# A change to a kernel

A Trainium2 kernel in raw Bass. Each change is traced through the code before it is run; then its result is given, and at the end why.

## The inputs

From the reference program:

~~~python
D_MODEL = 1024
BATCH = 1
SEQ = 256
DEPTH = 1
N_MEM = 256
EPS = 1e-6
S5_WIDTH = D_MODEL // 2
S5_GROUP = 16
S5_GROUPS = S5_WIDTH // S5_GROUP
S5_STATE = 64
DT_MIN = 1e-3
DT_MAX = 1e-1
M_WIDTH = D_MODEL // 2
M_HEADS = 4
M_HEAD_DIM = M_WIDTH // M_HEADS
M_CONV = 4
M_CHUNK = 128
X_HEADS = 4
X_HEAD_DIM = D_MODEL // X_HEADS
D_FF = ((8 * D_MODEL // 3 + 255) // 256) * 256
FFN_CONV = 3
IN_WIDTHS = (S5_WIDTH, M_WIDTH, M_WIDTH, M_WIDTH, M_WIDTH, M_HEADS, M_HEADS, 2 * D_MODEL)
IN_WIDTH = sum(IN_WIDTHS)
DEPTH_2 = 2
Q_BLOCK = 128
LN_EPS = 1e-5
RMS_EPS = 1e-5
N_BUCKETS = 32
MAX_DISTANCE = 2048
N_BIAS_COLS = 16
A_HEADS = 4
A_QK = 64
A_V = 128
B_PAIRS = ((128, 1), (512, 4), (2048, 16))
B_HEADS = 4
B_DIM = 64
C_HEADS = 8
C_KV_GROUPS = 2
C_DIM = 64
CMP_LEN = 32
CMP_STRIDE = 16
CMP_HIDDEN = 256
SLC_BLOCK = 64
SLC_TOP_N = 16
SLC_Q_CHUNK = 32
WIN_SIZE = 512
D_HEADS = 8
D_Q_LORA = 384
D_KV_LORA = 256
D_NOPE = 64
D_ROPE = 32
D_V = 64
ROPE_THETA = 10000.0
CONV_W = 3
def setup_inputs(seed=0):
    out = dict(first_inputs(seed))
    for name, value in second_inputs(seed + 1).items():
        if name != "x":
            out[name + "_2"] = value
    return out
def setup_inputs(seed=0):
    import zlib
    import numpy as np
    out = dict(_drawn_inputs(seed))
    spreads = {}
    factors = {'s5_lam_re': 64.0,
     's5_lam_im': 41.72,
     's5_b_re': 60.504,
     's5_b_im': 59.528,
     's5_c_re': 58.384,
     's5_c_im': 59.496,
     's5_log_dt': 43.184,
     's5_b_glu': 8.0,
     'm_conv_b': 8.0,
     'm_b_i': 8.0,
     'm_norm_g': 4.997,
     'b_gate': 8.0,
     'x_norm_g': 8.0,
     'mem_norm_g': 8.0,
     'f_norm_g': 3.629,
     'f_conv_b': 7.372,
     'ev_lambda_2': 3.395,
     'ev_subln_2': 8.0,
     'od_cmp_pe_2': 8.0,
     'od_q_norm_2': 8.0,
     'od_kv_norm_2': 8.0,
     'ffn_conv_b_2': 8.0}
    for name, (base, spread) in spreads.items():
        noise = np.random.default_rng([zlib.crc32(name.encode()), seed]).standard_normal(out[name].shape)
        drawn = base * np.exp(spread * noise) if base else spread * noise
        out[name] = jnp.asarray(drawn.astype(out[name].dtype))
    for name, factor in factors.items():
        out[name] = (out[name] * factor).astype(out[name].dtype)
    return out
~~~

## The kernel

This version passes the check below. Parts that the changes do not touch are left out, as marked.

~~~python
import math
from contextlib import ExitStack, contextmanager
import concourse.bass as bass
from concourse import mybir
F32 = mybir.dt.float32
F32R = mybir.dt.float32r
BF16 = mybir.dt.bfloat16
I32 = mybir.dt.int32
ACT = mybir.ActivationFunctionType
ALU = mybir.AluOpType
AX = mybir.AxisListType
P = 128
SEQ, D, NT, KD = 256, 1024, 2, 8
H4, DH = 4, 128
S5N = 16
# ... lines 16 to 18 left out
RING = 6
RAW = 3
SLOT = 2048
NEG = -1.0e30
RMS_EPS_1, RMS_EPS_2, LN_EPS = 1e-6, 1e-5, 1e-5
ALPHA = 4.0 ** 0.25
LAM_INIT = 0.8 - 0.6 * math.exp(0.0)
NCMP = 15
NCLS = 21
REV = 383
C_ID, C_FLIP, C_TRI, C_ONE, C_MASK, C_HALF, C_ROPE, C_END = 0, 128, 256, 384, 512, 640, 642, 706
VECS = [
# ... lines 31 to 33 left out
    [("s5_lam_re", 16), ("s5_lam_im", 16), ("od_cmp_pe_2", 32), ("f_conv_b", 44)],
    [("f_conv_w01", 88)],
# ... lines 36 to 41 stand in the diff
        self.sem, self.base, self.off = nc_sem, 0, 0
    @property
    def val(self):
        return self.base + self.off
    def add(self, n=1):
        self.off += n
        return self.val
# ... lines 49 to 54 left out
        tok = (count.sem, count.add())
# ... lines 56 to 60 left out
        tok = (self.sem, self.add())
# ... lines 62 to 64 left out
def need(eng, *toks):
    for t in toks:
        if t is not None:
            (eng.eng if isinstance(eng, Engine) else eng).wait_ge(t[0], t[1])
# ... lines 69 to 81 left out
class Kernel:
    def __init__(self, nc, ins, out):
        self.nc, self.I, self.out = nc, ins, out
# ... lines 85 to 89 left out
    def setup(self):
        nc = self.nc
        self.PE = Engine(nc.tensor, self.sem("s_pe"), False)
        self.A = Engine(nc.scalar, self.sem("s_act"), True)
        self.V = Engine(nc.vector, self.sem("s_dve"), True)
        self.G = Engine(nc.gpsimd, self.sem("s_pool"), True)
        self.s_out = Count(self.sem("s_out"))
        self.wfill = [Count(self.sem(f"s_fill{i}")) for i in range(RING)]
        self.wdone = Count(self.sem("s_wdone"))
        self.rows_fill = [Count(self.sem(f"s_rows{i}")) for i in range(2)]
        self.slot = 0
        self.X = self.sb("X", [P, NT, D])[:, :, :]
        self.hT = self.sb("hT", [P, KD, SEQ])[:, :, :]
        self.rowsb = self.sb("rowsb", [P, 2, D])
        self.cst = self.sb("cst", [P, C_END])
# ... lines 105 to 112 left out
        self.ps = self.ctx.enter_context(nc.psum_tensor("ps", [P, 8, 512], F32))
        self.bank_free = [[] for _ in range(8)]
        self.unit_bank = 0
        self.ident = self.cst[:, C_ID:C_ID + P]
# ... lines 117 to 119 left out
    def sm(self, n):
        a = self.small[:, self.smalls:self.smalls + n]
        self.smalls += n
        assert self.smalls <= 1024
        return a
    def place(self, at, *dims):
        n = math.prod(dims)
        assert at + n <= self.arena_cols, (at, n)
        a = self.ar[:, at:at + n]
        names = "abcd"[:len(dims)]
        if len(dims) == 1:
            return a
        return a.rearrange(f"p ({' '.join(names)}) -> p {' '.join(names)}", **dict(zip(names[1:], dims[1:])))
    def col(self, name, i):
        for b, vs in enumerate(VECS):
            r = 0
            for n, k in vs:
                if n == name:
                    return self.vecT[:, b, bass.ds(r + i, 1)] if not isinstance(i, int) else self.vecT[:, b, r + i:r + i + 1]
                r += k
        raise KeyError(name)
    def cols(self, name, n):
        for b, vs in enumerate(VECS):
            r = 0
            for m, k in vs:
                if m == name:
                    return self.vecT[:, b, r:r + n]
# ... lines 147 to 154 stand in the diff
        self.wh = self.sb("w_high", [P, 2, SLOT], F32R)
        self.wl = self.sb("w_low", [P, 2, SLOT], F32R)
        self.hTr = self.sb("hT_parts", [P, 2, KD, SEQ], F32R)[:, :, :, :]
        self.gTr = self.sb("gT_parts", [P, 2, 2, 2, SEQ], F32R)
        self.arena_cols = 26624
        self.ar = self.sb("arena_late", [P, self.arena_cols])
        self.raw_fill = [Count(self.sem(f"s_raw_fill{i}")) for i in range(RAW)]
        self.split = [Count(self.sem(f"s_split{i}")) for i in range(RAW)]
# ... lines 163 to 167 left out
    def fetch(self, entry=None):
        nc, A, V = self.nc, self.A, self.V
        if entry is None:
            if not self.plan:
                return
            entry = self.plan.pop(0)
        dims, parts, split = entry
        r = self.raw_i
        self.raw_i = (r + 1) % RAW
        n = math.prod(dims)
        names = "abcd"[:len(dims)]
        shape = lambda a: a.rearrange(f"p ({' '.join(names)}) -> p {' '.join(names)}", **dict(zip(names[1:], dims[1:])))
        if self.raw_user[r] is not None:
            need(nc.sync, self.raw_user[r])
        elif not isinstance(self.split[r].val, int) or self.split[r].val > 0:
            nc.sync.wait_ge(self.split[r].sem, self.split[r].val)
        for dst, src in parts(shape(self.raw[:, r, 0:n])):
            nc.sync.dma_start(dst, src).then_inc(self.raw_fill[r].sem, 16)
            self.raw_fill[r].add(16)
        fill = (self.raw_fill[r].sem, self.raw_fill[r].val)
        if not split:
            self.fetched.append((r, None, shape(self.raw[:, r, 0:n]), self.raw_fill[r]))
            return
        self.raw_user[r] = None
        s = self.part_i
        self.part_i = 1 - s
        need(A, fill, (self.wdone.sem, self.wdone.val))
        h = n // 2
        for i in range(2):
            c = slice(i * h, (i + 1) * h)
            t = A(nc.scalar.copy(self.wh[:, s, c], self.raw[:, r, c]))
            need(V, t)
            ins = nc.vector.tensor_tensor(self.wl[:, s, c], self.raw[:, r, c], self.wh[:, s, c].bitcast(F32), ALU.subtract)
            V(ins) if i == 0 else V.into(self.split[r], ins)
        self.fetched.append((r, True, (shape(self.wh[:, s, 0:n]), shape(self.wl[:, s, 0:n])), self.split[r]))
    def next_unit(self, entry=None):
        r, split, views, ready = self.fetched.pop(0)
        tok = (ready.sem, ready.val)
# ... lines 206 to 208 left out
    def weight(self, *parts):
        nc, s = self.nc, self.slot
        self.slot = (s + 1) % RING
        if not isinstance(self.wdone.val, int) or self.wdone.val >= RING:
            nc.sync.wait_ge(self.wdone.sem, self.wdone.val - RING + 1)
        for dst, src in parts:
            nc.sync.dma_start(dst, src).then_inc(self.wfill[s].sem, 16)
            self.wfill[s].add(16)
        nc.tensor.wait_ge(self.wfill[s].sem, self.wfill[s].val)
# ... lines 218 to 222 left out
    def unit_done(self, ins):
        ins.then_inc(self.wdone.sem, 1)
        return (self.wdone.sem, self.wdone.add())
    def take_bank(self, b):
        need(self.PE, *self.bank_free[b])
        self.bank_free[b] = []
    def next_bank(self, banks=(4, 5, 6, 7)):
        self.unit_bank = (self.unit_bank + 1) % len(banks)
        return banks[self.unit_bank]
    def project(self, kind, w, c0, xT, evac, k=KD, n=256, banks=(4, 5, 6, 7), src=None, lhs_toks=(), per=None):
        nc = self.nc
        per = per or (SLOT // k if n == 256 else n)
# ... lines 235 to 252 left out
    def project_late(self, kind, xT, evac, n=256, banks=(4, 5, 6, 7), lhs_toks=()):
# ... lines 254 to 257 left out
        per = (views[0] if split else views).shape[2]
# ... lines 259 to 267 left out
        for hh in range(halves):
# ... lines 269 to 271 left out
            for j in range(2):
                for kk in range(k):
                    for q, (w, x) in enumerate(pairs):
                        first, last = kk == 0 and q == 0, kk == k - 1 and q == len(pairs) - 1
# ... lines 276 to 285 left out
    def to(self, dst, eng="V"):
# ... lines 287 to 300 left out
    def rstd(self, ss, n, eps):
        nc = self.nc
        t = self.V(nc.vector.tensor_scalar(ss, ss, 1.0 / n, eps, ALU.mult, ALU.add))
        need(self.A, t)
        t = self.A(nc.scalar.activation(ss, ss, ACT.Sqrt))
        need(self.V, t)
        return self.V(nc.vector.reciprocal(ss, ss))
# ... lines 308 to 314 stand in the diff
            w = min(2, kt - k0)
            for kk in range(w):
                for t in range(NT):
                    mm = nc.tensor.transpose(self.ps[:, b, (2 * kk + t) * P:(2 * kk + t + 1) * P],
                                             src[:, t, (k0 + kk) * P:(k0 + kk + 1) * P], self.ident)
            tok = self.PE(mm)
            if gain is None:
# ... lines 322 to 324 left out
                toks = [t1]
            else:
                for kk in range(w):
                    src_, g = self.ps[:, b, kk * 256:kk * 256 + 256], self.col(gain, k0 + kk)
                    if k0 % 4 == 0:
                        need(self.V, tok)
                        last = self.V(nc.vector.tensor_scalar(dst[:, k0 + kk, :], src_, g, None, ALU.mult))
                    else:
                        need(self.A, tok)
                        last = self.A(nc.scalar.activation(dst[:, k0 + kk, :], src_, ACT.Copy, scale=g))
# ... lines 335 to 343 stand in the diff
            self.take_bank(b)
            for kk in range(2):
                for t in range(NT):
                    mm = nc.tensor.transpose(self.ps[:, b, (2 * kk + t) * P:(2 * kk + t + 1) * P],
                                             src[:, t, (k0 + kk) * P:(k0 + kk + 1) * P], self.ident)
            tok = self.PE(mm)
# ... lines 350 to 355 stand in the diff
                t = V(nc.vector.tensor_tensor(lo, bank, hi.bitcast(F32), ALU.subtract))
            else:
                for kk in range(2):
                    t = A(nc.scalar.activation(hi[:, kk, :], bank[:, kk, :], ACT.Copy, scale=self.col(gain, k0 + kk)))
                need(V, t)
                for kk in range(2):
                    t = V(nc.vector.scalar_tensor_tensor(lo[:, kk, :], bank[:, kk, :], self.col(gain, k0 + kk),
                                                         hi[:, kk, :].bitcast(F32), ALU.mult, ALU.subtract))
# ... lines 364 to 370 stand in the diff
        need(self.V, tok)
# ... lines 372 to 405 stand in the diff
        self.s_mem = self.sem("s_mem")
        self.MEM = self.rowsb[:, :, :]
        nc.sync.dma_start(self.X[:, :, :], I["x"][0].rearrange("(t p) d -> p t d", p=P)).then_inc(self.s_x, 16)
        nc.sync.dma_start(self.cst[:, :], I["cst"]).then_inc(self.s_x, 16)
# ... lines 410 to 412 left out
        flat = {
# ... lines 414 to 418 left out
            "f_conv_w01": I["f_conv_w"][0, 0:2].rearrange("j (m c) -> (j m) c", c=P),
# ... lines 420 to 425 stand in the diff
        n = 0
        self.vec_rows = []
        for b, vs in enumerate(VECS):
            r = 0
            for name, k in vs:
                src = flat[name] if name in flat else I[name][0].rearrange("(m c) -> m c", c=P)
                nc.scalar.dma_start(VR[r:r + k, b, :], src).then_inc(s_vec, 16)
# ... lines 433 to 435 left out
        self.LD = self.place(15360, P)
        ld2 = self.sm(2)
        nc.scalar.dma_start(ld2[0:S5N, :], I["s5_log_dt"][0].rearrange("(n g) -> n g", g=2)).then_inc(s_vec, 16)
# ... lines 439 to 441 left out
        t = self.V(nc.vector.tensor_copy(self.LD[0:S5N, :].rearrange("n (g p) -> n g p", g=2),
                                         bc(ld2[0:S5N, :], 2, [S5N, 2, 64])))
        need(self.PE, (s_vec, n), self.x_tok)
# ... lines 445 to 458 stand in the diff
        self.Bf = [self.place(20480 + i * 512, S5N, 32) for i in range(2)]
        Cn = [self.place(21504 + i * 512, 4, 2, 64) for i in range(2)]
        for b in self.Bf:
            t = self.G(nc.gpsimd.memset(b, 0.0))
# ... lines 463 to 473 left out
        nc, V = self.nc, self.V
# ... lines 475 to 489 left out
        nc, V, PE = self.nc, self.V, self.PE
# ... lines 491 to 514 left out
        for _ in range(2):
# ... lines 516 to 539 left out
        G, g = self.G, nc.gpsimd
# ... lines 541 to 570 left out
        tok = PE(mm)
# ... lines 572 to 585 left out
        tok = PE(mm)
# ... lines 587 to 599 left out
        tok = V(v.scalar_tensor_tensor(t1_, t1_, -1.0, t2, ALU.mult, ALU.subtract))
        self.bank_free[2] = self.bank_free[3] = [tok]
# ... lines 602 to 604 left out
        nc, PE = self.nc, self.PE
# ... lines 606 to 614 left out
    def s5_scan(self, c4, tok):
        nc, V, G = self.nc, self.V, self.G
        v = nc.vector
        W = [self.place(14336 + i * 1024, 4, SEQ) for i in range(6)]
# ... lines 619 to 626 left out
        tok = V(v.tensor_tensor(t1, br, Ti, ALU.mult))
# ... lines 628 to 640 left out
        tok = V(v.tensor_tensor(zr, zr, t1, ALU.subtract))
# ... lines 642 to 647 left out
        nc, V, PE = self.nc, self.V, self.PE
# ... lines 649 to 657 left out
        tok = self.cp_free = PE(mm)
# ... lines 659 to 661 left out
        self.bank_free[b] = [t]
        need(self.A, t)
        return self.A(nc.scalar.activation(yT[:, c4, :], yT[:, c4, :], ACT.Gelu_apprx_tanh))
    def mlstm_gates(self, gif_tok, gif):
        nc, V, A, PE = self.nc, self.V, self.A, self.PE
        v = nc.vector
        bias = self.sm(8)
        s_b = self.sem("s_gate_bias")
        nc.gpsimd.dma_start(bias[:, 0:4], self.I["m_b_i"][0].partition_broadcast(P)).then_inc(s_b, 16)
        nc.gpsimd.dma_start(bias[:, 4:8], self.I["m_b_f"][0].partition_broadcast(P)).then_inc(s_b, 16)
# ... lines 672 to 677 left out
        need(A, (V.sem, V.val))
        A(nc.scalar.activation(e, fx, ACT.Abs))
        A(nc.scalar.activation(e, e, ACT.Exp, scale=-1.0))
# ... lines 681 to 694 left out
        self.bank_free[b] = [t]
# ... lines 696 to 708 left out
        E = self.place(15360, 8, P)
        V(v.tensor_reduce(amax, AR[:, 0:4, :], AX.X, ALU.max))
        t = V(v.tensor_tensor(E, AR, bc(self.cst[:, C_MASK:C_MASK + P], 1, [P, 8, P]), ALU.add))
        self.bank_free[0] = self.bank_free[1] = [t]
# ... lines 713 to 726 left out
        A(nc.scalar.activation(self.em, self.em, ACT.Exp, scale=-1.0))
# ... lines 728 to 730 left out
        self.E = E
        return t
    def mlstm(self, qkp, qk_tok, va, v_tok, o, o_tok, yT):
        nc, V, A, PE = self.nc, self.V, self.A, self.PE
# ... lines 735 to 754 left out
        self.bank_free[2] = [t]
# ... lines 756 to 768 left out
        E = self.E
        S = self.place(14336, 8, P)
# ... lines 771 to 773 left out
        self.bank_free[0] = self.bank_free[1] = [t]
# ... lines 775 to 778 left out
        self.bank_free[4] = self.bank_free[5] = [t2]
# ... lines 780 to 787 left out
        self.bank_free[0] = self.bank_free[1] = [t]
# ... lines 789 to 805 left out
        for g in range(4):
            src = self.ps[:, 4 + g, 0:264].rearrange("p (h d) -> p h d", h=2)[:, :, 0:129]
# ... lines 808 to 810 left out
        for g in range(2):
            n0 = 4 + 2 * g
            src = self.ps[:, g, 0:264].rearrange("p (h d) -> p h d", h=2)[:, :, 0:129]
# ... lines 814 to 816 left out
        den, ss = self.sm(8), self.sm(8)
        need(A, (V.sem, V.val))
# ... lines 819 to 827 left out
        V(v.tensor_tensor(sq, h8, h8, ALU.mult))
        V(v.tensor_reduce(ss, sq, AX.X, ALU.add))
# ... lines 830 to 836 stand in the diff
        sc = [self.place(self.att_at + i * 1024, 1024) for i in range(2)]
        pt = [self.place(self.att_at + 2048 + i * 1024, 1024) for i in range(2)]
        nm, dn = ([self.sm(8) for _ in range(2)] for _ in range(2))
        sc_free, pt_free = [None, None], [None, None]
        for i in range(n + 1):
            if i < n:
                g, p = groups[i], i % 2
                S = self.ps[:, 2 * p:2 * p + 2, :].rearrange("p a n -> p (a n)")
                self.take_bank(2 * p)
                self.take_bank(2 * p + 1)
                need(PE, *g.get("toks", ()))
                for c0, w, lhsTs, rhss in g["qk"]:
                    for kk, (l, r) in enumerate(zip(lhsTs, rhss)):
# ... lines 850 to 855 stand in the diff
                bl = g["blocks"]
                kw = bl[0][1]
                g["pt"] = []
                for b0 in range(0, len(bl), 4):
# ... lines 860 to 862 left out
                    for j in range(m):
                        c0, w = bl[b0 + j]
# ... lines 865 to 871 left out
            if i < n:
# ... lines 873 to 875 left out
                if g["bias"] is not None:
                    for view in g["bias"](S, sc[p]):
                        o_, s_, b_ = view
                        t = V(v.scalar_tensor_tensor(o_, s_, g["scale"], b_, ALU.mult, ALU.add))
                    src, esc = sc[p], 1.0
                else:
                    src, esc = S, g["scale"]
                segs = g["segs"]
                w = segs[0][1]
                tv = V(v.tensor_reduce(nm[p][:, 0:len(segs)], src[:, segs[0][0]:segs[0][0] + w * len(segs)]
                                       .rearrange("p (s w) -> p s w", s=len(segs)), AX.X, ALU.max, negate=True))
                if g.get("clamp"):
                    tv = V(v.tensor_scalar(nm[p][:, 0:len(segs)], nm[p][:, 0:len(segs)], -NEG * 0.1, None, ALU.min))
                if esc != 1.0:
                    tv = V(v.tensor_scalar(nm[p][:, 0:len(segs)], nm[p][:, 0:len(segs)], esc, None, ALU.mult))
                need(A, tv)
                for j, (c0, w) in enumerate(segs):
                    ta = A(nc.scalar.activation(sc[p][:, c0:c0 + w], src[:, c0:c0 + w], ACT.Exp, bias=nm[p][:, j:j + 1],
# ... lines 894 to 899 stand in the diff
                self.take_bank(ob)
                need(PE, *g["pt"])
                for c0, nn, terms in g["pv"]:
                    for kk, (b, r) in enumerate(terms):
                        mm = nc.tensor.matmul(self.ps[:, ob, c0:c0 + nn], pt[p][0:kw, b * P:(b + 1) * P], r,
# ... lines 905 to 911 left out
                need(V, t)
# ... lines 913 to 920 stand in the diff
        self.BTl = self.place(base, NCLS, 256)
        fl = self.place(8192, NCLS, 256)
# ... lines 923 to 925 left out
        s_oh, s_row, s_fl = self.sem("s_oh"), self.sem("s_bias_row"), self.sem("s_flip")
# ... lines 927 to 930 left out
        nc.scalar.dma_start(oh[0:33, :, :], self.I["oh"]).then_inc(s_oh, 16)
        rb = self.I["rel_bias_2"]
        n = 32
        nc.scalar.dma_start(tb[0:32, 0:8], rb[:, 0:8]).then_inc(s_oh, 16)
        nc.scalar.dma_start(tb[0:32, 9:21], rb[:, 4:16]).then_inc(s_oh, 16)
        need(PE, (s_oh, 48))
        cls = ((0, 9), (9, 4), (13, 4), (17, 4))
        for c, (c0, w) in enumerate(cls):
# ... lines 939 to 942 left out
        for c, (c0, w) in enumerate(cls):
# ... lines 944 to 948 left out
        for c, (c0, w) in enumerate(cls):
            nc.sync.dma_start(scr[c0:c0 + w, :], rows[0:w, c, :]).then_inc(s_row, 16)
        need(nc.sync, (s_row, 64))
        for h in range(NCLS):
            if h < 9:
                row = h
            else:
# ... lines 956 to 976 stand in the diff
    def ffn(self, at, w_up, w_down, hT_tok, cols, kind, residual):
        nc, V, A, PE = self.nc, self.V, self.A, self.PE
        v = nc.vector
        down = w_down.rearrange("(k p) n -> p k n", p=P)
        y = [[self.place(at + 1024 * p + 512 * j, 2, SEQ) for j in range(2)] for p in range(2)]
# ... lines 982 to 993 left out
        def unit_before():
            return (self.wdone.sem, self.wdone.val)
        def up(p, j, following):
            _, _, (wh, wl) = self.next_unit(following)
            free, b = self.up_free[2 * p + j], 4 + 2 * p + j
            if not isinstance(free.val, int) or free.val:
                need(PE, (free.sem, free.val))
# ... lines 1001 to 1006 left out
        def conv(i, p, j, done):
            b, free, g = 4 + 2 * p + j, self.up_free[2 * p + j], self.g_done[p]
            need(A, done)
            if not isinstance(g.val, int) or g.val:
                need(A, (g.sem, g.val))
            for m in range(2):
                ta = A(nc.scalar.activation(y[p][j][:, m, :], self.ps[:, b, m * 256:m * 256 + 256], ACT.Identity,
                                            bias=cols("b", halves[j], i * 2 + m), scale=cols(2, halves[j], i * 2 + m)))
            need(V, ta)
            for m in range(2):
                for d, tap in ((1, 1), (2, 0)):
                    ins = v.scalar_tensor_tensor(y[p][j][:, m, d:SEQ], self.ps[:, b, m * 256:m * 256 + 256 - d],
                                                 cols(tap, halves[j], i * 2 + m), y[p][j][:, m, d:SEQ], ALU.mult, ALU.add)
                    tv = V.into(free, ins) if m == 1 and d == 2 else V(ins)
# ... lines 1021 to 1024 left out
        def gate(p, gelu_tok, b_done):
# ... lines 1026 to 1028 left out
            ins = v.tensor_tensor(g32[p], y[p][0], other, ALU.mult)
# ... lines 1030 to 1032 left out
        def down_step(p, following, last=False):
            _, _, (wh, wl) = self.next_unit(following)
            g = self.g_done[p]
            need(PE, (g.sem, g.val))
# ... lines 1037 to 1078 left out
        down_step(1, entry_d(i))
        conv_b(i, 0, b_done)
# ... lines 1081 to 1087 stand in the diff
        for b in range(8):
            self.bank_free[b] = [t]
        return t
    def block1(self):
        nc, I, V, A, PE, G = self.nc, self.I, self.V, self.A, self.PE, self.G
        v = nc.vector
        X, hT = self.X, self.hT
# ... lines 1095 to 1106 left out
        W = self.place(16384, NT, D)
# ... lines 1108 to 1111 left out
        h_toks = self.transpose_all(W, hT, t, gain="mix_norm_g")
# ... lines 1113 to 1118 left out
        u_tok = (A.sem, A.val)
# ... lines 1120 to 1125 left out
        for c in range(2):
            dst = va[:, :, 2 * c:2 * c + 2, 0:P]
# ... lines 1128 to 1167 left out
        p_tok = (A.sem, A.val)
# ... lines 1169 to 1174 left out
        all_a = (A.sem, A.val)
# ... lines 1176 to 1207 left out
            self.project("F", I["w_br_m"][0], u * 512, yM, br_m(u), k=4, lhs_toks=ym_toks)
        for c in range(4):
# ... lines 1210 to 1219 stand in the diff
        for c in range(4):
            self.project_late("F", self.hparts, self.to(qT[:, 2 * c:2 * c + 2, :]), lhs_toks=h_toks)
        qt = (V.sem, V.val)
        groups = []
        for t in range(NT):
# ... lines 1225 to 1227 left out
            for hp in range(2):
                groups.append(dict(
                    toks=[qt, all_a], scale=1 / 16, bias=None,
                    qk=[(j * 256, 256, [qT[:, 2 * (2 * hp + j) + k, t * P:(t + 1) * P] for k in range(2)],
                         [kX[:, 2 * (2 * hp + j) + k, :] for k in range(2)]) for j in range(2)],
                    segs=[(0, 256), (256, 256)], blocks=[(b * P, P) for b in range(4)],
# ... lines 1234 to 1241 stand in the diff
        W, scr = self.place(4096, NT, D), self.place(6144, D)
        t = self.rms_rows(X, W, scr, D, RMS_EPS_1, self.x_done)
        h_toks = self.transpose_parts(W, t, gain="f_norm_g")
        def cols(tap, hf, m):
            name, r = {0: ("f_conv_w01", 0), 1: ("f_conv_w01", 44), 2: ("f_conv_w2", 0), "b": ("f_conv_b", 0)}[tap]
            return self.col(name, m + (hf * FT + r))
# ... lines 1248 to 1259 stand in the diff
            return ((k, per), lambda v: [(v, w.rearrange("(k p) n -> p k n", p=P)[:, :, c0:c0 + per])], split)
        def ffn_first(w_up, kind):
# ... lines 1262 to 1274 left out
        for c0 in (768, 896):
# ... lines 1276 to 1289 left out
        return plan
    def add_to_x(self, c, alpha=None):
# ... lines 1292 to 1302 stand in the diff
        keys = (t + 1) * P
        nk = t + 1
        nh = len(heads)
        def bias(S, sc):
# ... lines 1307 to 1314 left out
        return dict(
            toks=toks, vtoks=[self.bt_done], scale=scale, bias=bias,
# ... lines 1317 to 1320 left out
            pv=[(j * dv, dv, [(j * nk + kt, vrhs(h, kt)) for kt in range(nk)]) for j, h in enumerate(heads)],
            out=out, **kw)
# ... lines 1323 to 1329 stand in the diff
             for i in range(3)]
        y = self.place(14336, NT, 768)
        need(self.G, self.x_toks[0])
        for a in [qa] + [b[0] for b in B]:
            z_tok = self.G(nc.gpsimd.memset(a, 0.0))
# ... lines 1335 to 1357 left out
        toks = [(V.sem, V.val), (A.sem, A.val)]
        groups = []
        lr = [self.sm(4) for _ in range(2)]
        for t in range(NT):
            for mp in range(2):
                def out(ps, ri, t=t, mp=mp):
                    yv = y[:, t, 0:512].rearrange("p (h d) -> p h d", h=4)
# ... lines 1365 to 1369 left out
                    last = V(v.tensor_tensor(tmp, pv, bc(lr[t], 2, [P, 4, P]), ALU.mult))
# ... lines 1371 to 1376 left out
        for t in range(NT):
            keys, nk = (t + 1) * P, t + 1
            step = 2 if t == 0 else 1
            for h0 in range(0, 4, step):
                hh = list(range(h0, h0 + step))
                def bias(S, sc, t=t, hh=hh, keys=keys):
# ... lines 1383 to 1389 left out
                groups.append(dict(
                    toks=toks, vtoks=[self.bt_done], scale=0.125, bias=bias,
# ... lines 1392 to 1398 left out
        t = self.attention(groups)
        sq, ss = self.place(17408, 8, P), self.sm(8)
        for tt in range(NT):
            V(v.tensor_tensor(sq[:, 4 * tt:4 * tt + 4, :], y[:, tt, 0:512].rearrange("p (h d) -> p h d", h=4),
# ... lines 1403 to 1408 stand in the diff
        g_tok = self.load_rows(0, I["ev_subln_2"][0], self.rows_free, n=P)
        need(V, g_tok)
# ... lines 1411 to 1417 stand in the diff
        for c in range(4):
# ... lines 1419 to 1436 stand in the diff
            at[0] += math.prod(dims)
            assert at[0] <= self.bt_at
            return a
        qT, kT, vv = take(2, 4, SEQ), take(2, SEQ), take(NT, 2, P)
        Gt = take(NT, 696)
# ... lines 1442 to 1444 left out
        qf, kf = take(NT, 8, P), take(NT, 8, P)
        vm = take(NT, 512)
        KS = self.place(0, 4, SEQ)
        XS = self.place(1024, 2, 16, 2, NCMP)
        cqn, ckn = self.place(1984, NT, 384), self.place(2752, NT, 256)
# ... lines 1450 to 1456 stand in the diff
        pad_tok = t
        for c, n in ((0, 256), (256, 256), (512, 184)):
            self.project_late("T", self.hparts, self.to(Gt[:, :, c:c + n], "A"), n=n, lhs_toks=h_toks)
        g_tok = (A.sem, A.val)
        t1 = self.rms_rows(Gt[:, :, 24:408], cqn, scr[:, 0:384], 384, RMS_EPS_2, g_tok)
# ... lines 1462 to 1485 left out
        uq_tok = (V.sem, V.val)
# ... lines 1487 to 1493 left out
        vm_tok = (A.sem, A.val)
        need(V, pad_tok, g_tok, uq_tok)
        for tt in range(NT):
# ... lines 1497 to 1556 left out
        self.bank_free[4] = self.bank_free[5] = [kc_tok]
# ... lines 1558 to 1561 left out
        groups = []
        toks = [(V.sem, V.val), (A.sem, A.val), kc_tok]
# ... lines 1564 to 1581 left out
        for t in range(NT):
            n = NCMP if t else 7
            def bias(S, sc, t=t, n=n):
# ... lines 1585 to 1587 left out
            groups.append(dict(
                toks=toks, vtoks=[self.bt_done], scale=0.125, bias=bias, clamp=True,
# ... lines 1590 to 1594 left out
        for br in (1, 2):
            for t in range(NT):
                nh = 8 if t == 0 else 4
                for h0 in range(0, 8, nh):
                    groups.append(self.causal(
# ... lines 1600 to 1602 left out
                        lambda h, kt, br=br: vv[:, kt, br - 1, 64 * (h // 4):64 * (h // 4) + 64], 64,
                        nsa_out(t, br, h0, nh), toks))
        for t in range(NT):
            nh = 8 if t == 0 else 4
            for h0 in range(0, 8, nh):
# ... lines 1608 to 1610 left out
                groups.append(self.causal(
                    t, list(range(h0, h0 + nh)), lambda h: [qfT[:, h, :]], lambda h: [kfT[:, h, :]], 128,
                    [(0, nh, self.BTl[:, 8:9, :])], 96 ** -0.5,
                    lambda h, kt: vm[:, kt, 64 * h:64 * h + 64], 64, out, toks + m_toks + [vm_tok]))
        t = self.attention(groups)
        y_toks = self.transpose_parts(y, t, banks=(4, 5))
        for c in range(4):
            self.project_late("T", self.hparts, self.add_to_x(c, ALPHA), lhs_toks=y_toks)
# ... lines 1619 to 1627 stand in the diff
    with k.ctx:
        k.setup()
# ... lines 1630 to 1663 left out
def kernel(**inputs):
# ... lines 1665 to 1670 left out
    cst, oh = shape_constants()
    for name, a in [(n, inputs[n]) for n in _INS] + [("cst", cst), ("oh", oh)]:
        a = _np.ascontiguousarray(a)
        arrays[f"in_{name}"] = a
        ins[name] = nc.dram_tensor(f"in_{name}", a.shape, _mybir.dt.from_np(a.dtype), kind="ExternalInput").ap()
    ins["scratch"] = nc.dram_tensor("bias_rows", [NCLS + 1, 384], F32).ap()
# ... lines 1677 to 1680 left out
~~~

## The check

Each version is built for the chip and then run in the instruction-level simulator with its race detector on. The run must end, and the outputs must be finite and agree with the reference within bounds. A version can fail by a data race, a semaphore race, a deadlock, NaN or inf, wrong values, a read of memory that it has not written, or a refusal by the build. The simulator fills memory that was never written with NaN and refuses most reads of bytes that still belong to an earlier tile.

## Change 1, to the kernel above

~~~diff
--- before.py
+++ after.py
@@ -36,6 +36,7 @@
     [("f_conv_w2", 44), ("ffn_conv_b_2", 44)],
     [("ffn_conv_w_20", 66)],
     [("ffn_conv_w_21", 66)],
+    [("ln_g_2", 32), ("ln_b_2", 32)],
 ]
 class Count:
     def __init__(self, nc_sem):
@@ -147,8 +148,10 @@
                 r += k
     def late_memory(self):
         nc = self.nc
+        assert self.slot == 0 and RAW == RING - 3
+        need(nc.sync, (self.wdone.sem, self.wdone.val - 3))
         state = [(e.sem, e.val) for e in (self.PE, self.A, self.V, self.G)] + [(self.wdone.sem, self.wdone.val)]
-        for e in (self.PE, self.A, self.V, self.G, nc.sync):
+        for e in (self.PE, self.A, self.V, self.G):
             need(e, *state)
         self.early.close()
         self.raw = self.sb("raw", [P, RAW, SLOT])
@@ -308,7 +311,7 @@
     def transpose_all(self, src, dst, src_tok, gain=None, kt=KD, banks=(4, 5, 6, 7)):
         nc = self.nc
         toks = []
-        need(self.PE, src_tok)
+        need(self.PE, *(src_tok if isinstance(src_tok, list) else [src_tok]))
         for k0 in range(0, kt, 2):
             b = self.next_bank(banks)
             self.take_bank(b)
@@ -335,9 +338,9 @@
                 toks = toks[-1:] + [last]
                 self.bank_free[b] = [last]
         return toks
-    def transpose_parts(self, src, src_tok, gain=None, kt=KD, banks=(4, 5, 6, 7)):
+    def transpose_parts(self, src, src_tok, gain=None, kt=KD, banks=(4, 5, 6, 7), norm=None):
         nc, V, A = self.nc, self.V, self.A
-        need(self.PE, src_tok)
+        need(self.PE, *(src_tok if isinstance(src_tok, list) else [src_tok]))
         need(A, (self.wdone.sem, self.wdone.val))
         for k0 in range(0, kt, 2):
             b = self.next_bank(banks)
@@ -350,6 +353,21 @@
             need(A, tok)
             bank = self.ps[:, b, :].rearrange("p (a n) -> p a n", a=2)
             hi, lo = self.hTr[:, 0, k0:k0 + 2, :], self.hTr[:, 1, k0:k0 + 2, :]
+            if norm is not None:
+                c0 = norm[0] * KD + k0
+                x32 = self.place(norm[1] + k0 * 256, 2, SEQ)
+                need(V, tok)
+                for kk in range(2):
+                    g, b_ = self.col("ln_g_2", c0 + kk), self.col("ln_b_2", c0 + kk)
+                    if k0 % 4 == 0:
+                        t = V(nc.vector.tensor_scalar(x32[:, kk, :], bank[:, kk, :], g, b_, ALU.mult, ALU.add))
+                    else:
+                        t = A(nc.scalar.activation(x32[:, kk, :], bank[:, kk, :], ACT.Identity, bias=b_, scale=g))
+                self.bank_free[b] = [t]
+                need(A, t)
+                need(V, A(nc.scalar.copy(hi, x32)))
+                t = V(nc.vector.tensor_tensor(lo, x32, hi.bitcast(F32), ALU.subtract))
+                continue
             if gain is None:
                 t = A(nc.scalar.copy(hi, bank))
                 need(V, t)
@@ -364,7 +382,7 @@
             self.bank_free[b] = [t]
         self.hparts = (self.hTr[:, 0], self.hTr[:, 1])
         return [t]
-    def rms_rows(self, src, dst, scratch, n, eps, tok):
+    def rms_rows(self, src, dst, scratch, n, eps, tok, gain_row=None):
         nc = self.nc
         ss = self.sm(NT)
         need(self.A, tok)
@@ -372,34 +390,44 @@
         for t in range(NT):
             ta = self.A(nc.scalar.activation(scratch, src[:, t, :], ACT.Square, accum_out=ss[:, t:t + 1]))
         need(self.V, ta)
-        self.rstd(ss, n, eps)
-        for t in range(NT):
-            tv = self.V(nc.vector.tensor_scalar(dst[:, t, :], src[:, t, :], ss[:, t:t + 1], None, ALU.mult))
-        return tv
+        t = self.rstd(ss, n, eps)
+        if gain_row is not None:
+            return [self.V(nc.vector.scalar_tensor_tensor(dst[:, t, :], src[:, t, :], ss[:, t:t + 1], gain_row, ALU.mult, ALU.mult))
+                    for t in range(NT)][-1:]
+        need(self.A, t)
+        ta = self.A(nc.scalar.activation(dst[:, 0, :], src[:, 0, :], ACT.Copy, scale=ss[:, 0:1]))
+        return [ta, self.V(nc.vector.tensor_scalar(dst[:, 1, :], src[:, 1, :], ss[:, 1:2], None, ALU.mult))]
     def load_rows(self, i, src, tok, n=D):
         s = self.rows_fill[i]
         need(self.nc.gpsimd, tok)
         self.nc.gpsimd.dma_start(self.rowsb[:, i, 0:n], src.partition_broadcast(P)).then_inc(s.sem, 16)
         return (s.sem, s.add(16))
-    def layer_norm(self, l, j, tok):
-        nc, X = self.nc, self.X
-        g_tok = self.load_rows(0, self.I["ln_g_2"][l, j], self.rows_free)
-        b_tok = self.load_rows(1, self.I["ln_b_2"][l, j], self.rows_free)
-        st = self.sm(NT * 12).rearrange("p (t c s) -> p t c s", t=NT, c=2)
-        mv = self.sm(NT * 2).rearrange("p (t s) -> p t s", t=NT)
-        need(self.V, *tok)
+    def row_stats(self, c, xs, per):
+        if c == 0:
+            self.st = self.sm(NT * per * 6).rearrange("p (t c s) -> p t c s", t=NT, c=per)
         for t in range(NT):
-            for c in range(2):
-                self.V(nc.vector.bn_stats(st[:, t, c, :], X[:, t, c * 512:(c + 1) * 512]))
-            self.V(nc.vector.bn_aggr(mv[:, t, :], st[:, t, :, :]))
+            tok = self.V(self.nc.vector.bn_stats(self.st[:, t, c, :], xs[:, t, :]))
+        return tok
+    def layer_norm(self, l, j, last=False):
+        nc, X, V, A = self.nc, self.X, self.V, self.A
+        self.g_tok = self.load_rows(0, self.I["ln_g_2"][l, j], self.rows_free)
+        self.b_tok = self.load_rows(1, self.I["ln_b_2"][l, j], self.rows_free)
+        mv, sh = (self.sm(NT * 2).rearrange("p (t s) -> p t s", t=NT) for _ in range(2))
+        for t in range(NT):
+            V(nc.vector.bn_aggr(mv[:, t, :], self.st[:, t, :, :]))
         self.rstd(mv[:, :, 1], 1.0, LN_EPS)
-        need(self.V, g_tok, b_tok)
+        t = V(nc.vector.scalar_tensor_tensor(sh[:, 0, 0:1], mv[:, 0, 0:1], -1.0, mv[:, 0, 1:2], ALU.mult, ALU.mult))
+        need(A, t)
+        ta = A(nc.scalar.activation(X[:, 0, :], X[:, 0, :], ACT.Identity, bias=sh[:, 0, 0:1], scale=mv[:, 0, 1:2]))
+        tv = V(nc.vector.tensor_scalar(X[:, 1, :], X[:, 1, :], mv[:, 1, 0:1], mv[:, 1, 1:2], ALU.subtract, ALU.mult))
+        return [ta, tv]
+    def affine(self, *toks):
+        nc, X, G = self.nc, self.X, self.G
+        need(G, self.g_tok, self.b_tok, *toks)
         for t in range(NT):
-            self.V(nc.vector.tensor_scalar(X[:, t, :], X[:, t, :], mv[:, t, 0:1], mv[:, t, 1:2], ALU.subtract, ALU.mult))
-            self.V(nc.vector.tensor_tensor(X[:, t, :], X[:, t, :], self.rowsb[:, 0, :], ALU.mult))
-            tv = self.V(nc.vector.tensor_tensor(X[:, t, :], X[:, t, :], self.rowsb[:, 1, :], ALU.add))
-        self.rows_free = tv
-        return tv
+            G(nc.gpsimd.tensor_tensor(X[:, t, :], X[:, t, :], self.rowsb[:, 0, :], ALU.mult))
+            self.x_ready = G(nc.gpsimd.tensor_tensor(X[:, t, :], X[:, t, :], self.rowsb[:, 1, :], ALU.add))
+        self.rows_free = self.x_ready
     def load_constants(self):
         nc, I = self.nc, self.I
         self.s_x = self.sem("s_x")
@@ -420,6 +448,8 @@
             "f_conv_w2": I["f_conv_w"][0, 2].rearrange("(m c) -> m c", c=P),
             "ffn_conv_b_2": I["ffn_conv_b_2"].rearrange("j (m c) -> (j m) c", c=P),
             "ffn_conv_w_20": I["ffn_conv_w_2"][0].rearrange("j (m c) -> (j m) c", c=P),
+            "ln_g_2": I["ln_g_2"].rearrange("l j (m c) -> (l j m) c", c=P),
+            "ln_b_2": I["ln_b_2"].rearrange("l j (m c) -> (l j m) c", c=P),
             "ffn_conv_w_21": I["ffn_conv_w_2"][1].rearrange("j (m c) -> (j m) c", c=P),
         }
         s_vec = self.sem("s_vec")
@@ -445,14 +475,14 @@
         for b, r in enumerate(self.vec_rows):
             nc.tensor.transpose(self.ps[:, b // 4, (b % 4) * P:(b % 4) * P + r], VR[0:r, b, :], self.ident[0:r, 0:r])
         need(self.PE, t)
-        tok = self.PE(nc.tensor.transpose(self.ps[:, 1, 256:256 + S5N], self.LD[0:S5N, :], self.ident[0:S5N, 0:S5N]))
+        tok = self.PE(nc.tensor.transpose(self.ps[:, 1, 384:384 + S5N], self.LD[0:S5N, :], self.ident[0:S5N, 0:S5N]))
         self.logdt = self.sm(S5N)
         need(self.V, tok)
         for b, r in enumerate(self.vec_rows):
             self.V(nc.vector.tensor_copy(self.vecT[:, b, 0:r], self.ps[:, b // 4, (b % 4) * P:(b % 4) * P + r]))
-        self.vec_tok = self.V(nc.vector.tensor_copy(self.logdt, self.ps[:, 1, 256:256 + S5N]))
+        self.vec_tok = self.V(nc.vector.tensor_copy(self.logdt, self.ps[:, 1, 384:384 + S5N]))
         self.bank_free[0] = self.bank_free[1] = [self.vec_tok]
-        self.rows_free = None
+        self.rows_free = self.x_ready = None
     def s5_load(self):
         nc, I = self.nc, self.I
         self.s_s5 = self.sem("s_s5")
@@ -830,7 +860,7 @@
         self.rstd(ss, DH, RMS_EPS_1)
         t = V(v.tensor_tensor(h8, h8, bc(ss, 2, [P, 8, P]), ALU.mult))
         return self.transpose_all(h8.rearrange("p (c h) d -> p c (h d)", c=2), yT, t, gain="m_norm_g", kt=4)
-    def attention(self, groups):
+    def attention(self, groups, filler=None):
         nc, V, A, PE = self.nc, self.V, self.A, self.PE
         v = nc.vector
         n = len(groups)
@@ -850,6 +880,7 @@
                         mm = nc.tensor.matmul(S[:, c0:c0 + w], l, r, start=kk == 0, stop=kk == len(lhsTs) - 1)
                 t = PE(mm)
                 g["qk_done"] = t
+            copy = filler() if filler else None
             if i >= 1:
                 g, p = groups[i - 1], (i - 1) % 2
                 need(PE, g["exp"])
@@ -894,6 +925,9 @@
                                                 scale=esc, accum_out=dn[p][:, j:j + 1]))
                 self.bank_free[2 * p] = self.bank_free[2 * p + 1] = [ta, tv]
                 g["exp"] = ta
+            if copy:
+                copy()
+                copy = filler()
             if i >= 1:
                 g, p = groups[i - 1], (i - 1) % 2
                 ob = 6 + p
@@ -913,8 +947,10 @@
                 last = g["out"](self.ps[:, ob, :], dn[p][:, 0:ns])
                 self.bank_free[ob] = [last]
                 g["done"] = last
+            if copy:
+                copy()
         return last
-    def bias_tiles(self):
+    def bias_rows(self):
         nc, V, PE = self.nc, self.V, self.PE
         v = nc.vector
         base = self.bt_at
@@ -956,21 +992,25 @@
                 hh, c = divmod(h - 9, 3)
                 row = 9 + 4 * c + hh
             nc.sync.dma_start(fl[:, h, :], bass.AP(tensor=scr.tensor, offset=row * 384, ap=[[1, P], [1, 256]])).then_inc(s_fl, 16)
-        need(PE, (s_fl, 16 * NCLS))
-        f2, b2 = fl.rearrange("p h j -> p (h j)"), self.BTl.rearrange("p h j -> p (h j)")
-        need(V, (s_row, 64), (s_oh, 48))
-        c0 = 0
-        while c0 < NCLS * 256:
-            w = min(512, NCLS * 256 - c0)
-            b = self.next_bank()
-            self.take_bank(b)
-            t = PE(nc.tensor.matmul(self.ps[:, b, 0:w], self.cst[:, C_FLIP:C_FLIP + P], f2[:, c0:c0 + w], start=True, stop=True))
-            need(V, t)
-            t = V(v.tensor_copy(b2[:, c0:c0 + w], self.ps[:, b, 0:w]))
-            self.bank_free[b] = [t]
-            c0 += w
-        self.bt_done = t
-        return t
+        self.fl, self.fl_toks, self.flipped = fl, [(s_fl, 16 * NCLS)], 0
+        self.row_toks = [(s_row, 64), (s_oh, 48)]
+    def flip(self, banks=(5,)):
+        nc, V, PE = self.nc, self.V, self.PE
+        f2, b2 = self.fl.rearrange("p h j -> p (h j)"), self.BTl.rearrange("p h j -> p (h j)")
+        c0 = 512 * self.flipped
+        if c0 >= NCLS * 256:
+            return
+        self.flipped += 1
+        w = min(512, NCLS * 256 - c0)
+        b = self.next_bank(banks)
+        self.take_bank(b)
+        need(PE, *self.fl_toks)
+        t = PE(nc.tensor.matmul(self.ps[:, b, 0:w], self.cst[:, C_FLIP:C_FLIP + P], f2[:, c0:c0 + w], start=True, stop=True))
+        def copy():
+            need(V, t, *self.row_toks)
+            self.bt_done = V(nc.vector.tensor_copy(b2[:, c0:c0 + w], self.ps[:, b, 0:w]))
+            self.bank_free[b] = [self.bt_done]
+        return copy
     def up_entry(self, w_up, hf, i):
         up = w_up.rearrange("(k p) (b c) -> p k b c", p=P, c=256)
         return ((KD, 256), lambda v: [(v, up[:, :, bass.ds(i + hf * FI, 1), :].rearrange("p k b c -> p k (b c)"))], True)
@@ -1081,7 +1121,7 @@
         gate(0, gelu(0, conv_tok), b_done)
         down_step(0, None, last=True)
         t = (self.wdone.sem, self.wdone.val)
-        need(V, t)
+        need(V, t, self.x_ready)
         for tt in range(NT):
             for hf in range(2):
                 t = V(residual(self.X[:, tt, hf * 512:(hf + 1) * 512], self.ps[:, 2 * tt + hf, :]))
@@ -1210,10 +1250,11 @@
             self.project("T", I["w_out"][0], c * 256, M, self.add_to_x(c), lhs_toks=[self.m_tok])
         self.late_memory()
         self.plan = self.late_plan()
-        self.fetch()
         self.att_at, self.bt_at = 0, self.arena_cols - NCLS * 256
         W, scr = self.place(4096, NT, D), self.place(6144, D)
         t = self.rms_rows(X, W, scr, D, RMS_EPS_1, self.x_done)
+        self.fetch()
+        self.bias_rows()
         h_toks = self.transpose_parts(W, t, gain="x_norm_g")
         qT = self.place(4096, 8, SEQ)
         y = self.place(6144, NT, D)
@@ -1234,8 +1275,9 @@
                     pv=[(j * 256, 256, [(2 * j + kt, vX[:, kt, (2 * hp + j) * 256:(2 * hp + j + 1) * 256]) for kt in range(2)])
                         for j in range(2)],
                     out=lambda ps, ri, out=out, hp=hp: out(ps, ri, hp=hp)))
-        t = kx_free = self.attention(groups)
-        self.bias_tiles()
+        t = kx_free = self.attention(groups, filler=self.flip)
+        self.flip()()
+        assert self.flip() is None
         y_toks = self.transpose_parts(y, t, banks=(4, 5))
         for c in range(4):
             self.project_late("T", self.hparts, self.add_to_x(c), lhs_toks=y_toks)
@@ -1248,12 +1290,9 @@
         t = self.ffn(0, I["f_w_up"][0], I["f_w_down"][0], h_toks, cols, 1,
                      lambda x, ps: v.tensor_tensor(x, x, ps, ALU.add))
         g_tok = self.load_rows(0, I["final_norm_g"], kx_free)
-        t = self.rms_rows(X, X, self.place(6144, D), D, RMS_EPS_1, t)
         need(V, g_tok)
-        for tt in range(NT):
-            t = V(v.tensor_tensor(X[:, tt, :], X[:, tt, :], self.rowsb[:, 0, :], ALU.mult))
-        self.rows_free = t
-        self.x_toks = [t]
+        self.x_toks = self.rms_rows(X, X, self.place(6144, D), D, RMS_EPS_1, t, gain_row=self.rowsb[:, 0, :])
+        self.rows_free = self.x_toks[0]
     def late_plan(self):
         I = self.I
         def unit(w, c0, k=KD, per=256, split=True):
@@ -1292,11 +1331,12 @@
         nc, V = self.nc, self.V
         def f(hh, bank, tok):
             xs = self.X[:, :, c * 256:(c + 1) * 256]
-            need(V, tok)
+            need(V, tok, self.x_ready)
             if alpha is None:
                 self.x_done = V(nc.vector.tensor_tensor(xs, xs, bank, ALU.add))
             else:
                 self.x_done = V(nc.vector.scalar_tensor_tensor(xs, xs, alpha, bank, ALU.mult, ALU.add))
+                self.row_stats(c, xs, 4)
             return self.x_done
         return f
     def causal(self, t, heads, q, k, kp, bt, scale, vrhs, dv, out, toks, **kw):
@@ -1323,7 +1363,7 @@
     def even_layer(self):
         nc, I, V, A, PE = self.nc, self.I, self.V, self.A, self.PE
         v = nc.vector
-        h_toks = self.transpose_parts(self.X, self.x_toks[0])
+        h_toks = self.transpose_parts(self.X, self.x_toks)
         qa, ka = self.place(4096, 8, SEQ), self.place(6144, 4, SEQ)
         va = self.place(7168, NT, 512)
         B = [[self.place(8192 + i * 2048, 4, SEQ), self.place(9216 + i * 2048, 2, SEQ), self.place(9728 + i * 2048, 2, SEQ)]
@@ -1403,6 +1443,7 @@
                               y[:, tt, 0:512].rearrange("p (h d) -> p h d", h=4), ALU.mult))
         V(v.tensor_reduce(ss, sq, AX.X, ALU.add))
         self.rstd(ss, P, RMS_EPS_2)
+        V(v.tensor_scalar(ss, ss, 1.0 - LAM_INIT, None, ALU.mult))
         for tt in range(NT):
             yv = y[:, tt, 0:512].rearrange("p (h d) -> p h d", h=4)
             t = V(v.tensor_tensor(yv, yv, bc(ss[:, 4 * tt:4 * tt + 4], 2, [P, 4, P]), ALU.mult))
@@ -1411,7 +1452,6 @@
         gain = bc(self.rowsb[:, 0, 0:P], 1, [P, 4, P])
         for tt in range(NT):
             yv = y[:, tt, 0:512].rearrange("p (h d) -> p h d", h=4)
-            V(v.tensor_scalar(yv, yv, 1.0 - LAM_INIT, None, ALU.mult))
             t = V(v.tensor_tensor(yv, yv, gain, ALU.mult))
         self.rows_free = t
         y_toks = self.transpose_parts(y, t, kt=6, banks=(4, 5))
@@ -1419,18 +1459,21 @@
             self.project_late("T", self.hparts, self.add_to_x(c, ALPHA), lhs_toks=y_toks)
         self.layer_tail(0)
     def layer_tail(self, l):
-        I, v = self.I, self.nc.vector
-        t = self.layer_norm(l, 0, [self.x_done])
-        h_toks = self.transpose_parts(self.X, t)
+        I, v, PE = self.I, self.nc.vector, self.PE
+        h_toks = self.transpose_parts(self.X, self.layer_norm(l, 0), norm=(2 * l, 3072))
+        self.affine((PE.sem, PE.val))
         def cols(tap, hf, m):
             return self.col("ffn_conv_b_2", m + l * FT) if tap == "b" else self.col(f"ffn_conv_w_2{l}", m + tap * FT)
         t = self.ffn(0, I["ffn_w_up_2"][l], I["ffn_w_down_2"][l], h_toks, cols, 2,
                      lambda x, ps: v.scalar_tensor_tensor(x, x, ALPHA, ps, ALU.mult, ALU.add))
-        self.x_toks = [self.layer_norm(l, 1, [t])]
+        for c in range(2):
+            self.row_stats(c, self.X[:, :, c * 512:(c + 1) * 512], 2)
+        self.x_toks = self.layer_norm(l, 1)
     def odd_layer(self):
         nc, I, V, A, PE, G = self.nc, self.I, self.V, self.A, self.PE, self.G
         v = nc.vector
-        h_toks = self.transpose_parts(self.X, self.x_toks[0])
+        h_toks = self.transpose_parts(self.X, self.x_toks, norm=(1, 0))
+        self.affine((PE.sem, PE.val))
         at = [4096]
         def take(*dims):
             a = self.place(at[0], *dims)
@@ -1450,7 +1493,6 @@
         scr = self.place(3264, 384)
         rt = [self.place(3648 + 128 * i, 8, 16) for i in range(2)]
         kr = self.place(3904, 32)
-        need(G, self.x_toks[0])
         G(nc.gpsimd.memset(qT, 0.0))
         for a in (qf, kf):
             t = G(nc.gpsimd.memset(a[:, :, :, 96:128], 0.0))
@@ -1619,9 +1661,13 @@
         self.layer_tail(1)
     def store(self):
         nc = self.nc
-        need(nc.sync, *self.x_toks)
-        nc.sync.dma_start(self.out[0].rearrange("(t p) d -> p t d", p=P), self.X[:, :, :]).then_inc(self.s_out.sem, 16)
-        self.s_out.add(16)
+        for t, E, e in ((0, self.V, nc.vector), (1, self.G, nc.gpsimd)):
+            x = self.X[:, t, :]
+            need(E, self.g_tok, self.b_tok, *self.x_toks)
+            E(e.tensor_tensor(x, x, self.rowsb[:, 0, :], ALU.mult))
+            need(nc.sync, E(e.tensor_tensor(x, x, self.rowsb[:, 1, :], ALU.add)))
+            nc.sync.dma_start(self.out[0, t * P:(t + 1) * P, :], x).then_inc(self.s_out.sem, 16)
+            self.s_out.add(16)
         nc.sync.wait_ge(self.s_out.sem, self.s_out.val)
 def program(nc, ins, out):
     k = Kernel(nc, ins, out)
~~~

### Trace

1. Hunks, in order.
- `VECS`: one more row, 64 vectors.
- `late_memory`: `nc.sync` leaves the barrier and waits for `wdone.val - 3`.
- `transpose_all`, `transpose_parts`: token lists; a `norm` path with `x32`, ScalarE and VectorE on the bank.
- `rms_rows`: tile 0 moves to ScalarE; returns a list; `gain_row`.
- `row_stats`, `layer_norm`, `affine`: statistics split off, gain and bias on GpSimd, `x_ready`.
- `flat`; log-dt transpose moves to bank 1 columns 384:400.
- `attention`: `filler`; `bias_tiles` becomes `bias_rows` and `flip` (bank 5).
- `ffn`, `add_to_x`: wait for `x_ready`.
- `block1`: `fetch` moved, `bias_rows` early, final norm.
- `even_layer`, `layer_tail`, `odd_layer`, `store`: token lists, `norm` places, a GpSimd wait removed, two stores.

2. `VECS`. The old log-dt place 256 is row `b = 6` (bank 1, column 2·128), so rows 0 to 5 existed, and the new row 6 takes 256:320. Log-dt at 384:400 is clear of it. Printed rows number five, so one row lies in the omitted lines, which agrees. The sizes of `VR` and `vecT` (lines 105 to 112, 410 to 412) are left out.

3. `late_memory`. After `self.early.close()`, `raw` is the first allocation, 3 × 2048 columns. With `slot == 0` the last three units used ring slots 3, 4, 5, so `wdone.val - 3` frees slots 0 to 2. The first `fetch` writes raw slot 0 only. Whether `raw` lies on ring slots 0 to 2 depends on omitted allocation lines.

4. Does `nc.sync` write the late arena too early? `bias_rows` now runs right after `self.fetch()`. Its `fl` loads follow `need(nc.sync, (s_row, 64))`. The `s_row` stores read `rows`, made from PE matmuls that come after the barrier; the wait between them is in omitted lines 939 to 948. The `oh` and `tb` loads are on `nc.scalar`, which still passes the full barrier. Their places (lines 923 to 930) are left out. `fl` covers 8192:13568; `W` 4096:6144, `scr` 6144:7168, `y` 6144:8192 and `att_at` 0:4096 stay below it.

5. `rms_rows`, common path. `rstd` ends on VectorE; `need(self.A, t)` orders ScalarE's read of `ss[:, 0:1]`. Both tokens are returned, and both transposers unpack lists. `src` was already awaited by `need(self.A, tok)` and `need(self.V, tok)`. In `odd_layer`, `t1` is now a list; its consumer is in omitted lines 1462 to 1485. If it passed `t1` to plain `need`, `wait_ge(t[0], t[1])` would receive two tuples; `cqn` being row-major suggests a transposer, but this cannot be settled from the print.

6. `rms_rows` with `gain_row`. `need(V, g_tok)` precedes. In-place writes of `X` follow `need(self.V, ta)`, the last Square read on ScalarE. `[-1:]` gives a list of one token, so `self.x_toks[0]` is valid for `rows_free` and for `need(self.G, self.x_toks[0])`.

7. `flip` inside `attention`. 21·256 = 5376 = 10·512 + 256, so 11 flips. Cross attention has 4 groups, trips i = 0 to 4, two flips each: 10, and `self.flip()()` is the eleventh, c0 = 5120, w = 256. The assertion holds. `next_bank((5,))` gives 5 and resets `unit_bank` to 0.

8. Is bank 5 shared between a flip and its delayed copy? In trip i the flip does `take_bank(5)`, which empties `bank_free[5]`, then the matmul; `copy()` comes after the softmax part. Between them stand the probability transposes of group i−1, whose bank choice is in omitted lines 860 to 871. Banks 0 to 3 hold scores and 6, 7 hold outputs, so these transposes have bank 4, or 4 and 5. Each group here has `range(4)` blocks, so `range(0, len(bl), 4)` makes one trip, b0 = 0. If the bank follows b0 it is one bank; if it alternates by `p` or `next_bank`, bank 5 would be overwritten before the copy. The deciding line is not printed. The second flip follows `copy()` through `take_bank(5)`, and only banks 6, 7 are written before its copy.

9. Deadlock in the flips? The first flip makes PE wait for `s_fl` at 336, which needs `nc.sync` to reach the `fl` loads. These stand ahead of later fetches in the sync stream and depend only on earlier work: PE's, VectorE's and the `oh` and `tb` loads on `nc.scalar`, with what those wait for. VectorE's `copy` waits for a matmul emitted earlier; PE's `take_bank(5)` waits for a copy emitted earlier. Every wait points backwards.

10. `norm` path, banks. Pairs k0 = 0, 4 are read by VectorE after `need(V, tok)`, pairs 2, 6 by ScalarE after `need(A, tok)`; one engine per bank, and `bank_free[b] = [t]`. ScalarE's copy waits for `t`; VectorE's subtract waits for the copy, which also covers `x32` written by ScalarE. The returned `t` is the last subtract, after all copies. `c0 = norm[0]·8 + k0` with `(l j m)`: `2l` is (l, 0), 1 is (0, 1), matching the norms.

11. `x32` places. `layer_tail`: 3072 up to 3072 + 6·256 + 512 = 5120. Earlier users are attention buffers; the ScalarE writes follow PE's transposes, which wait for VectorE's norm, which follows all of attention and the projections. `ffn` has `y` at 0:2048; the place of `g32` is omitted, but it is written after `hT_tok`. `odd_layer`: 0:2048, over the former `y`, last read by `gate` on VectorE before the norm. `KS`, `XS` come later.

12. `affine`. GpSimd rewrites `X` after `(PE.sem, PE.val)`, the token of the last transpose; those transposes waited for both `ta` and `tv`. The Trainium skill, GPSIMD Engine Reference, says consecutive Pool instructions are no barrier across cores for other cores' partitions; here each reads its own partitions, and `G` is built with the same flag as `V`. Next users of `X`, the `ffn` residual and `add_to_x`, wait for `x_ready`. `load_rows` waits for `rows_free = x_ready` before overwriting `rowsb`.

13. Removed `need(G, self.x_toks[0])`. The memsets now follow `affine` on GpSimd, which waited for the later PE token. `qT` starts at 4096, inside the old `x32` range 3072:5120, read long before by VectorE. Covered.

14. `layer_norm`. `row_stats` allocates at c = 0: 48 columns after projections, 24 after the FFN, all slots written before `bn_aggr`. If `f` were called twice per c (n = 256), `st` would be reallocated, harmlessly. ScalarE's in-place write of `X[:, 0, :]` follows `need(A, t)`, later than all VectorE reads. `small` grows by 2·(24 + 4 + 4) = 64 of 1024; the total cannot be formed. Moving `1 - LAM_INIT` onto `ss` is the same product.

15. `store`. VectorE and GpSimd work on separate halves after both load tokens and `x_toks`; each store waits for its own add; `s_out` ends at 32. The shared SBUF port only blocks.

16. Weighing. No printed line shows a fault. The open points lie in omitted lines, among them the bank of the probability transposes, the overlap of `raw` with early memory, the `small` total, the consumer of `t1`. The riskiest new access is the first `fetch` into `raw` without the barrier, closed by `need(nc.sync, (self.wdone.sem, self.wdone.val - 3))` with the assertion on `slot`. The forecast is a pass, with a data race as the likeliest alternative.

Verdict before the run: it passes the check (chance of passing: 57 in 100).

### Result

The version passed the check.

## Why change 1 passed

A near version failed with a data race:

~~~text
PsumBankConflict: PSUM bank conflict (core 0): Activation READ(ps) and the earlier DVE READ(ps) both use PSUM bank 5, partitions 0-31, and nothing orders them: the earlier instruction is DVE instruction #706 and engine Activation is only synchronized with DVE instructions through #705.
[cut]
~~~

From that version to this one:

~~~diff
--- before.py
+++ after.py
@@ -360,9 +360,14 @@
                 for kk in range(2):
                     g, b_ = self.col("ln_g_2", c0 + kk), self.col("ln_b_2", c0 + kk)
-                    t = A(nc.scalar.activation(hi[:, kk, :], bank[:, kk, :], ACT.Identity, bias=b_, scale=g))
-                    V(nc.vector.tensor_scalar(x32[:, kk, :], bank[:, kk, :], g, b_, ALU.mult, ALU.add))
-                need(V, t)
+                    if k0 % 4 == 0:
+                        t = V(nc.vector.tensor_scalar(x32[:, kk, :], bank[:, kk, :], g, b_, ALU.mult, ALU.add))
+                    else:
+                        t = A(nc.scalar.activation(x32[:, kk, :], bank[:, kk, :], ACT.Identity, bias=b_, scale=g))
+                self.bank_free[b] = [t]
+                need(A, t)
+                need(V, A(nc.scalar.copy(hi, x32)))
                 t = V(nc.vector.tensor_tensor(lo, x32, hi.bitcast(F32), ALU.subtract))
-            elif gain is None:
+                continue
+            if gain is None:
                 t = A(nc.scalar.copy(hi, bank))
                 need(V, t)
~~~

The place where the near version broke was the new `norm` path of `transpose_parts`, where ScalarE and VectorE both have work on transposed data in PSUM. The rule is in the Trainium skill, "PSUM — Partial Sum Buffer": two engines on one bank and quadrant at once collide, reads against reads included. The message applies the same rule.

In the near version each `kk` trip issued a ScalarE `activation` and a VectorE `tensor_scalar` on `bank[:, kk, :]`, with `need(V, t)` only after the loop. The message names an Activation read and an earlier DVE read of bank 5 with nothing between them. The message does not say which `kk` trip each read belongs to; inside the loop no wait orders any ScalarE read of the bank against any VectorE read of it.

The passing version gives each bank one reader through `if k0 % 4 == 0`. `self.bank_free[b] = [t]` holds PE off until that reader ends, and `hi` and `lo` are then built from `x32` in SBUF, ordered by `need(A, t)` and `need(V, A(nc.scalar.copy(hi, x32)))`. The older `gain` path also reads a bank from both engines, protected by `need(V, t)` before VectorE's loop. Neither version was run on a chip here.

The trace in hindsight. The forecast was right. Step 10 decided it: "one engine per bank", the property the near version lacked. Step 16 ranked the first `fetch` as riskiest and did not name this path. The count in step 14 is right: "grows by 2·(24 + 4 + 4) = 64". Per layer the new use is 48 + 24 + 8 + 8 = 88 against 2·28 = 56, so 32 per layer; the total 64 holds if `f` runs once per c. Steps 2, 3, 4, 5, 8 and 14 rested on left-out lines. The pass settles them for the simulator: vector buffer sizes, `raw` overlap, `t1` consumer, bank 5 between flip and copy, `small` total.

To carry over. When a change splits the evacuation of a PSUM bank between ScalarE and VectorE, check that each bank and quadrant has one reading engine at a time or a wait between the two on every loop trip; disjoint columns and read-only access do not make it safe.
